# A change to a kernel

A Trainium2 kernel in raw Bass. Each change is traced through the code before it is run; then its result is given, and at the end why.

## The inputs

From the reference program:

~~~python
D_MODEL = 1024
BATCH = 1
SEQ = 1024
DEPTH = 1
N_MEM = 256
RWKV_HEAD = 64
RWKV_WIDTH = D_MODEL
RWKV_HEADS = RWKV_WIDTH // RWKV_HEAD
DECAY_LORA = 64
AAA_LORA = 64
VRES_LORA = 32
RWKV_GN_EPS = 64e-5
CONV_WIDTH = D_MODEL
CONV_KERNEL = 31
LN_EPS = 1e-5
MEM_HEADS = 4
MEM_WIDTH = D_MODEL
MEM_HEAD_DIM = MEM_WIDTH // MEM_HEADS
N_BRANCH = 3
RMS_EPS = 1e-6
SHIFT_SIZES = (RWKV_WIDTH, RWKV_WIDTH, RWKV_WIDTH, DECAY_LORA, AAA_LORA)
REST_SIZES = (RWKV_WIDTH, 2 * CONV_WIDTH, CONV_WIDTH, MEM_WIDTH, MEM_WIDTH, N_BRANCH * D_MODEL)
RWKV_SHIFT = sum(SHIFT_SIZES)
N_IN = RWKV_SHIFT + sum(REST_SIZES)
_first_inputs = first_inputs
_narrow_inputs = first_inputs
DEPTH_2 = 2
GLA_HEADS = 4
GLA_DK = 32
GLA_DV = 64
GLA_RANK = 16
GLA_GATE_TEMP = 16.0
DIFF_HEADS = 4
DIFF_HD = 64
DIFF_DV = 2 * DIFF_HD
HGRN_HEADS = 4
HGRN_DK = 64
HGRN_DV = 64
CHUNK = 16
Q_BLOCK = 128
ROPE_THETA = 10000.0
EPS = 1e-6
F_FLOOR = 1e-30
GLA_W = GLA_HEADS * GLA_DV
IN_W = sum(IN_SIZES)
def setup_inputs(seed=0):
    out = dict(first_inputs(seed))
    for name, value in second_inputs(seed + 1).items():
        if name != "x":
            out[name + "_2"] = value
    return out
def setup_inputs(seed=0):
    import zlib
    import numpy as np
    out = dict(_drawn_inputs(seed))
    spreads = {}
    factors = {'norm_pre_2': 2.986,
     'norm_post_2': 6.221,
     'gla_wa2_fwd_2': 7.369,
     'gla_ba_fwd_2': 8.0,
     'gla_wa2_bwd_2': 7.09,
     'gla_ba_bwd_2': 8.0,
     'gla_norm_2': 8.0,
     'diff_lq1_2': 8.0,
     'diff_lk1_2': 8.0,
     'diff_lq2_2': 6.663,
     'diff_lk2_2': 8.0,
     'diff_norm_2': 8.0,
     'hgrn_lb_logits_2': 7.618,
     'hgrn_norm_2': 8.0}
    for name, (base, spread) in spreads.items():
        noise = np.random.default_rng([zlib.crc32(name.encode()), seed]).standard_normal(out[name].shape)
        drawn = base * np.exp(spread * noise) if base else spread * noise
        out[name] = __import__('jax').numpy.asarray(drawn.astype(out[name].dtype))
    for name, factor in factors.items():
        out[name] = (out[name] * factor).astype(out[name].dtype)
    return out
~~~

## The kernel

This version passes the check below. Parts that the changes do not touch are left out, as marked.

~~~python
import numpy as np
import concourse.bass as bass
from concourse import mybir
S = 1024
D = 1024
NMEM = 256
CB = 64
NCH = S // CB
NT = 8
C05 = float(np.exp(-0.5))
CONV_K = 31
VECS = {}
def vec_layout():
    at = 0
    for name, n in [("g_norm", 8), ("mu_shift", 25), ("w0", 8), ("a0", 8), ("k_k", 8), ("k_a", 8),
                    ("r_k", 8), ("gn_g", 8), ("gn_b", 8), ("b_glu", 16), ("b_dw", 8), ("ln_g", 8),
                    ("ln_b", 8), ("b_proj_conv", 8), ("g_mem_norm", 8), ("g_final", 8), ("w_dw", 31 * 8),
                    ("norm_pre_2", 16), ("norm_post_2", 16), ("gla_ba_fwd_2", 2), ("gla_ba_bwd_2", 2),
                    ("gla_norm_2", 2), ("diff_norm_2", 2), ("hgrn_lb_logits_2", 4), ("hgrn_norm_2", 2),
                    ("eps", 4)]:
        VECS[name] = at
        at += n
    return at
NV = vec_layout()
OM = NV
NVX = NV + 25
# ... lines 27 to 30 left out
class Program:
    def __init__(self, nc, ctx):
        self.nc, self.ctx = nc, ctx
        self.q = {e: [] for e in ("pe", "act", "dve", "pool", "sp")}
        self.sem = {e: ctx.enter_context(nc.semaphore(f"s_{e}")) for e in ("pe", "act", "dve", "pool")}
        self.n = {e: 0 for e in self.q}
        self.nd = 0
    def mark(self, name):
        self.part = name
    def dsem(self):
        self.nd += 1
        return [self.ctx.enter_context(self.nc.semaphore(f"s_dma{self.nd}")), 0]
    def op(self, e, fn, waits=(), sig=True):
        waits = list(flat(waits))
        if e in ("act", "dve", "pool") and self.n[e]:
            waits.append((e, self.n[e]))
        if sig:
            self.n[e] += 1
        self.q[e].append((fn, waits, (self.sem[e], 1) if sig else None))
        return (e, self.n[e])
    def dma(self, out, in_, ds, waits=(), e="sp"):
        ds[1] += 16
        self.q[e].append((lambda e: e.dma_start(out, in_), list(flat(waits)), (ds[0], 16)))
        return (ds[0], ds[1])
    def play(self, e, eng):
        seen = {}
        for fn, waits, inc in self.q[e]:
            for s, v in waits:
                sem = self.sem[s] if isinstance(s, str) else s
                key = s if isinstance(s, str) else id(s)
                if seen.get(key, 0) < v:
                    eng.wait_ge(sem, v)
                    seen[key] = v
            ins = fn(eng)
            if inc:
                ins.then_inc(*inc)
def flat(x):
    if x is None:
        return
    if isinstance(x, tuple) and len(x) == 2 and isinstance(x[1], int):
        yield x
        return
    for y in x:
        yield from flat(y)
class Ring:
    def __init__(self, items):
        self.items = items
        self.ready = [(i, []) for i in range(len(items))]
    def take(self):
        i, free = self.ready.pop(0)
        return i, self.items[i], free
    def give(self, i, *toks):
        self.ready.append((i, list(flat(toks))))
class Banks:
    def __init__(self, psum, first, n):
        self.psum = psum
        self.ready = [(first + i, []) for i in range(n)]
    def one(self):
        names = [i for i, _ in self.ready]
        lone = [x for x in self.ready if x[0] ^ 1 not in names]
        i, free = (lone or self.ready)[0]
        self.ready = [x for x in self.ready if x[0] != i]
        return (i,), self.psum[:, 512 * i:512 * i + 512], free
    def pair(self):
        names = [i for i, _ in self.ready]
        at = [max(names.index(i), names.index(i ^ 1)) for i in names if i ^ 1 in names]
        i = names[min(at)] & ~1
        free = [x for x in self.ready if x[0] & ~1 == i]
        self.ready = [x for x in self.ready if x[0] & ~1 != i]
        return (i, i + 1), self.psum[:, 512 * i:512 * i + 1024], [t for _, t in free]
    def give(self, who, *toks):
        self.ready += [(i, list(flat(toks))) for i in who]
class Slots:
    def __init__(self, banks, two):
        self.take = banks.pair if two else banks.one
        self.give = banks.give
def run(g):
    try:
        while True:
            next(g)
    except StopIteration as e:
        return e.value
class Filler:
    def __init__(self, g):
        self.g, self.live, self.owed = g, True, 0.0
    def step(self, n=1.0):
        self.owed += n
        while self.owed >= 1 and self.live:
            self.owed -= 1
            try:
                next(self.g)
            except StopIteration:
                self.live = False
    def finish(self):
        while self.live:
            self.step()
def weave(main, *fillers):
    for _ in main:
        for f, n in fillers:
            f.step(n)
def build(nc, ctx, A, out):
    f32 = mybir.dt.float32
    i32 = mybir.dt.int32
    ALU = mybir.AluOpType
    ACT = mybir.ActivationFunctionType
    AX = mybir.AxisListType
    MUL, ADD, SUB, MAX, MIN = ALU.mult, ALU.add, ALU.subtract, ALU.max, ALU.min
    P = Program(nc, ctx)
    NW = 5
    W0, CST = 32768, 32768 + NW * 1024
    TMP, TOP = CST + (NVX + NC1 + 3) // 4 * 4, 52992
    arena = ctx.enter_context(nc.sbuf_tensor("arena", [128, TOP], f32))
    psum = ctx.enter_context(nc.psum_tensor("psum", [128, 4096], f32))
    maskt = ctx.enter_context(nc.sbuf_tensor("maskt", [128, 2], i32))
    def sl(o, n):
        return arena[:, o:o + n]
    def cols3(ap, a):
        return ap.rearrange("p (a b) -> p a b", a=a)
    HT = cols3(sl(0, 8192), 8)
    BA = cols3(sl(8192, 8192), 8)
    BB = cols3(sl(16384, 8192), 8)
    BC = cols3(sl(24576, 8192), 8)
# ... lines 153 to 155 left out
    def V(name, i=0, rows=None):
        c = VECS[name] + i
        return vec[:, c:c + 1] if rows is None else vec[rows[0]:rows[1], c:c + 1]
    EPS6, EPSGN, EPSLN, L12 = (V("eps", i) for i in range(4))
    ident = cst[:, C_ID:C_ID + 128]
    ones = cst[:, C_ONE:C_ONE + 128]
# ... lines 162 to 167 left out
    wring = Ring([sl(W0 + 1024 * i, 1024) for i in range(NW)])
    wsem = [P.dsem() for _ in range(NW)]
    lower, upper = Banks(psum, 0, 4), Banks(psum, 4, 4)
    big, sm = Slots(lower, True), Slots(upper, False)
    def mm(o, l, r, start, stop, waits=(), sig=False):
        return P.op("pe", lambda e: e.matmul(o, l, r, start=start, stop=stop), waits, sig)
    def tr(o, i, waits=(), sig=False, idn=None):
        idn = ident if idn is None else idn
        return P.op("pe", lambda e: e.matmul(o, i, idn, start=True, stop=True, is_transpose=True), waits, sig)
    def act(o, i, f, waits=(), bias=0.0, scale=1.0, acc=None):
        return P.op("act", lambda e: e.activation(o, i, f, bias=bias, scale=scale, accum_out=acc), waits)
    def tt(o, a, b, op, waits=(), e="dve"):
        return P.op(e, lambda g: g.tensor_tensor(o, a, b, op), waits)
    def stt(o, a, s, b, op0, op1, waits=()):
        return P.op("dve", lambda g: g.scalar_tensor_tensor(o, a, s, b, op0, op1), waits)
    def ts(o, a, s1, s2, op0, op1=None, waits=(), e="dve"):
        if op1 is None:
            return P.op(e, lambda g: g.tensor_scalar(o, a, s1, None, op0), waits)
        return P.op(e, lambda g: g.tensor_scalar(o, a, s1, s2, op0, op1), waits)
    def cp(o, a, waits=(), e="dve"):
        return P.op(e, lambda g: g.tensor_copy(o, a), waits)
    def fill(o, v, waits=(), e="pool"):
        return P.op(e, lambda g: g.memset(o, v), waits)
    d0 = P.dsem()
    t_x = P.dma(BC, A["x"], P.dsem())
    t_c = [P.dma(vec[:, 0:NV], A["vecs"], d0), P.dma(cst, A["cst"], d0)]
    t_c = t_c[-1]
    mu = vec[:, VECS["mu_shift"]:VECS["mu_shift"] + 25]
    t_om = ts(vec[:, OM:OM + 25], mu, -1.0, 1.0, MUL, ADD, t_c)
    def load_w(src, n=1024):
        i, ap, free = wring.take()
        t = P.dma(ap[:, 0:n], src, wsem[i], free)
        return i, ap[:, 0:n], t
    def proj(src, rhs, t_rhs, n=S, m=128, kt=8, deep=2, big=big):
        wi, wap, tw = load_w(src, kt * m)
        w3 = wap.rearrange("p (k c) -> p k c", k=kt)
        bi, ps, free = big.take()
        first = [tw, free, t_rhs]
        q = 0
        for h in range((n + 511) // 512):
            c0, c1 = h * 512, min(n, h * 512 + 512)
            for k in range(kt):
                t = mm(ps[0:m, c0:c1], w3[:, k, :], rhs[:, k, c0:c1], k == 0, k == kt - 1, first,
                       sig=(c1 == n and k == kt - 1))
                first = ()
                q += 1
                if q % deep == 0:
                    yield
        wring.give(wi, t)
        return bi, ps[0:m, 0:n], t
    def proj_tok(src, lhs, t_lhs, ntt, dst, tw_extra=(), big=big):
        wi, wap, tw = load_w(src)
        w3 = wap.rearrange("p (k c) -> p k c", k=8)
        bi, ps, free = big.take()
        first = [tw, free, t_lhs]
        for j in range(ntt):
            for k in range(8):
                t = mm(ps[:, 128 * j:128 * j + 128], lhs[:, k, 128 * j:128 * j + 128], w3[:, k, :],
                       k == 0, k == 7, first, sig=(j == ntt - 1 and k == 7))
                first = ()
            yield
        wring.give(wi, t)
        t = act(dst, cols3(ps[:, 0:128 * ntt], ntt), ACT.Copy, [t, tw_extra])
        big.give(bi, t)
        return t
    def ones_sum(src, t_src, n, mat, big=big):
        bi, ps, free = big.take()
        for k, s in enumerate(src):
            for h in range((n + 511) // 512):
                c0, c1 = h * 512, min(n, h * 512 + 512)
                t = mm(ps[:, c0:c1], mat, s[:, c0:c1], k == 0, k == len(src) - 1,
                       [free, t_src[k], t_c], sig=True)
        return bi, ps[:, 0:n], t
    def rms_stat(src, t_src, n, tmp, t_tmp, dst, t_dst=(), big=big):
        bi, ps, free = big.take()
        bufs = [tmp[:, 0:n], tmp[:, n:2 * n]]
        used = [t_tmp, t_tmp]
        for k in range(8):
            b = bufs[k % 2]
            ta = act(b, src(k), ACT.Square, [t_src, used[k % 2]])
            for h in range((n + 511) // 512):
                c0, c1 = h * 512, min(n, h * 512 + 512)
                t = mm(ps[:, c0:c1], ones, b[:, c0:c1], k == 0, k == 7, [ta, free, t_c], sig=True)
            used[k % 2] = t
            yield
        t = act(dst, ps[:, 0:n], ACT.Sqrt, [t, t_dst], bias=EPS6, scale=1.0 / D)
        big.give(bi, t)
        t = P.op("dve", lambda e: e.reciprocal(dst, dst), t)
        return t, used
    P.mark('rms1')
    R0 = TMP
    t_r, _ = run(rms_stat(lambda k: BC[:, k, :], [t_x, t_c], S, sl(R0, 2048), (), sl(R0 + 2048, 1024)))
    t_h = []
    for k in range(8):
        t_h.append(stt(HT[:, k, :], BC[:, k, :], V("g_norm", k), sl(R0 + 2048, 1024), MUL, MUL, [t_r, t_c]))
    t_h = t_h[-1]
    P.mark('rwkv')
    LB = 16384
    G = sl(LB, 4096).rearrange("p (n h c) -> p n h c", n=NCH, h=2)
    X = sl(LB + 4096, 1024)
    XT = sl(LB + 5120, 1024)
    Y = sl(LB + 6144, 1024)
    BON = [sl(LB + 7168, 1024), sl(TMP + 11264, 1024)]
    UV = sl(LB + 8192, 2048).rearrange("p (n h c) -> p n h c", n=NCH, h=2)
    BT = cols3(sl(LB + 10240, 2048), NCH)
    AR = sl(LB + 12288, 2048).rearrange("p (n a c) -> p n a c", n=NCH, a=2)
    BK = sl(LB + 14336, 2048).rearrange("p (n a c) -> p n a c", n=NCH, a=2)
    bk_, br_, bv_, bsg, bcs, ba_, bkn, bkh, bt1 = (sl(TMP + 1024 * i, 1024) for i in range(9))
    lo = sl(TMP + 9216, 1024)
    lw = sl(TMP + 10240, 1024)
    small = TMP + 12288
    Sb = [sl(small, 64), sl(small + 64, 64)]
    Wb = sl(small + 128, 64)
    PC = [sl(small + 192, 16), sl(small + 208, 16)]
    assert small + 224 <= TOP, (small + 224, TOP)
    def ch(ap):
        return cols3(ap, NCH)
    def shifted(ct, dst, t_dst):
        bi, ps, t = yield from proj(A["w_in"][ct], HT, t_h)
        t = act(dst, ps, ACT.Copy, [t, t_dst, t_om], scale=vec[:, OM + ct:OM + ct + 1])
        t = stt(dst[:, 1:S], ps[:, 0:S - 1], V("mu_shift", ct), dst[:, 1:S], MUL, ADD, t)
        big.give(bi, t)
        return t
    t_lw = P.dma(lw, A["lora"], P.dsem(), [t_h])
    t_lo = run(shifted(24, lo, t_h))
    t_lo = act(lo[0:64, :], lo[0:64, :], ACT.Tanh, t_lo)
    YO = [sl(8192, 1024), sl(9216, 1024)]
    osem = [P.dsem(), P.dsem()]
    KINDS = ("o", "cu", "cg", "mg", "q", "g0", "g1", "g2")
    scr = {k: nc.dram_tensor(f"scr_{k}", (8, 128, 1024), f32, kind="Internal").ap() for k in KINDS + ("x",)}
    t_spill = {k: [None] * 8 for k in KINDS}
    stage = Ring([sl(10240 + 1024 * i, 1024) for i in range(4)])
    ssem = [P.dsem() for _ in range(4)]
    U = sl(14336, 1056)
    t_z = fill(U[:, 0:32], 0.0)
    C = {"u": (), "taps": None}
    def spill(kind, ct, i, t):
        t_spill[kind][ct] = P.dma(scr[kind][ct], stage.items[i], ssem[i], [t], e="act")
        stage.give(i, t_spill[kind][ct])
    def taps(ct, t):
        i, acc, free = stage.take()
        t = ts(acc, U[:, 2:2 + S], V("w_dw", ct), V("b_dw", ct), MUL, ADD, [t, free])
        for j in range(1, CONV_K):
            yield
            t = stt(acc, U[:, 2 + j:2 + j + S], V("w_dw", 8 * j + ct), acc, MUL, ADD, t)
        C["u"] = t
        spill("cu", ct, i, t)
    def side():
        for ct in range(NT):
            bi, ps, t = yield from proj(A["w_in"][41 + ct], HT, t_h)
            i, sg, free = stage.take()
            t_s = act(sg, ps, ACT.Sigmoid, [t, free], bias=V("b_glu", 8 + ct))
            big.give(bi, t_s)
            bi, ps, t = yield from proj(A["w_in"][33 + ct], HT, t_h)
            if C["taps"]:
                C["taps"].finish()
            t = stt(U[:, 32:32 + S], ps, V("b_glu", ct), sg, ADD, MUL, [t, t_s, t_z, C["u"]])
            big.give(bi, t)
            stage.give(i, t)
# ... lines 327 to 339 left out
    E = {"O": [(), ()], "v": (), "v_read": 0, "k": (), "r": (), "late": (), "AR": (), "BK": (), "BON": [(), ()], "PC": [(), ()]}
    def early(ct):
        t_k = yield from shifted(8 + ct, bk_, E["k"])
        t_sq = act(bt1, bk_, ACT.Square, [t_k, E["late"]], scale=V("k_k", ct))
        bi, ps, t = ones_sum([bt1], [t_sq], S, blk)
        yield
        t = ts(bt1, ps, 1e-24, None, MAX, waits=t)
        big.give(bi, t)
        t = act(bt1, bt1, ACT.Ln, t, scale=2.0 ** 24)
        t = act(bt1, bt1, ACT.Exp, t, bias=L12, scale=-0.5)
        t_kn = stt(bkn, bk_, V("k_k", ct), bt1, MUL, MUL, t)
        for half, b0, dst in ((0, "w0", bsg), (64, "a0", ba_)):
            bi, ps, free = big.take()
            for h in range(2):
                t = mm(ps[:, 512 * h:512 * h + 512], lw[half:half + 64, 128 * ct:128 * ct + 128],
                       lo[half:half + 64, 512 * h:512 * h + 512], True, True, [free, t_lw, t_lo], sig=True)
            yield
            t = act(dst, ps, ACT.Sigmoid, [t, E["late"]], bias=V(b0, ct))
            big.give(bi, t)
            if half == 0:
                t_sg = t
        t_a = t
        t_cs = P.op("dve", lambda e: e.tensor_tensor_scan(bcs, rst, bsg, 0.0, MUL, ADD), [t_sg, E["late"]])
        t_ex = tt(bsg, bcs, bsg, SUB, t_cs, e="pool")
        t_pc = act(PC[ct % 2].unsqueeze(2), ch(bcs)[:, :, CB - 1:CB], ACT.Exp, [t_cs, E["PC"][ct % 2]], scale=-C05)
        t_r = yield from shifted(ct, br_, E["r"])
        t1 = ts(bt1, ba_, 1.0, V("k_a", ct), SUB, MUL, [t_a, t_kn])
        t_kh = stt(bkh, bt1, 1.0, bk_, ADD, MUL, t1)
        t_ka = tt(ba_, ba_, bkn, MUL, [t1, t_kn], e="pool")
        t = stt(bt1, br_, V("r_k", ct), bkh, MUL, MUL, t_kh)
        assert E["v_read"] == ct
        t_v = yield from shifted(16 + ct, bv_, E["v"])
        bi, ps, t_b = ones_sum([bt1], [t], S, blk)
        yield
        t_bon = tt(BON[ct % 2], ps, bv_, MUL, [t_b, t_v, E["BON"][ct % 2]])
        big.give(bi, t_bon)
        E["part"] = (t_b, t_cs, t_ex, t_kh, t_kn, t_r, t_ka, t_v, t_bon, t_pc)
        yield
    def early2(ct):
        t_b, t_cs, t_ex, t_kh, t_kn, t_r, t_ka, t_v, t_bon, t_pc = E["part"]
        t = act(bt1, bcs, ACT.Exp, [t_b, t_cs], scale=-C05)
        t_ar = tt(AR[:, :, 1, :], ch(br_), ch(bt1), MUL, [t, t_r, E["AR"]])
        E["r"] = t_ar
        t = act(bk_, bsg, ACT.Exp, [t_ex, t_kh, t_kn], scale=-C05)
        t_ar = stt(AR[:, :, 0, :], ch(bkn), -1.0, ch(bk_), MUL, MUL, t)
        E["k"] = t_ar
        yield
        t = act(bt1, bcs, ACT.Exp, t_ar, scale=C05)
        for lo_, hi_, sb_, e_ in ((0, 64, 0, "pool"), (64, 128, 1, "dve")):
            rr = slice(lo_, hi_)
            ta = tt(BK[rr, :, sb_, :], ch(ba_)[rr], ch(bt1)[rr], MUL, [t, t_ka, E["BK"]], e=e_)
            tb = tt(BK[rr, :, 1 - sb_, :], ch(bkh)[rr], ch(bt1)[rr], MUL, [t, t_kh, E["BK"]], e=e_)
            t_ar = [t_ar, tb]
        E["late"] = t_ar
        E["tok"] = dict(ab=t_ar, v=t_v, bon=t_bon, pc=t_pc)
        yield
    def late(ct, T):
        for g in range(4):
            two = [sm.take() for h in range(2)]
# ... lines 399 to 411 left out
        t_x = cp(ch(X), id64.unsqueeze(1).to_broadcast([128, NCH, 64]), E.get("X"), e="pool")
# ... lines 413 to 439 left out
            def half(ap, j):
                return ap.rearrange("p (b two m) -> p b two m", two=2, m=m)[:, :, j, :]
# ... lines 442 to 547 left out
        E["y"] = (t_o, t_y)
    def late2(ct, T):
        Yo = YO[ct % 2]
        t_o, t_y = E["y"]
        bi, ps, t = ones_sum([Yo], [t_o], S, blk)
        yield
        t_c0 = stt(Yo, ps, -1.0 / 64, Yo, MUL, ADD, [t])
        big.give(bi, t_c0)
        t = act(Y, Yo, ACT.Square, [t_c0, E["Y"]])
        bi, ps, t = ones_sum([Y], [t], S, blk)
        yield
        t = act(X, ps, ACT.Ln, [t, t_y], bias=EPSGN, scale=1.0 / 64)
        big.give(bi, t)
        t = act(X, X, ACT.Exp, t, scale=-0.5)
        t = tt(Yo, Yo, X, MUL, [t, t_c0], e="pool")
        t_n = act(Yo, Yo, ACT.Identity, t, bias=V("gn_b", ct), scale=V("gn_g", ct))
        t_n = tt(Yo, Yo, BON[ct % 2], ADD, [t_n, T["bon"]], e="pool")
        E["BON"][ct % 2] = t_n
        bi, ps, t = yield from proj(A["w_in"][25 + ct], HT, t_h)
        t = act(X, ps, ACT.Sigmoid, [t, t_n])
        t = tt(X, ps, X, MUL, t)
        big.give(bi, t)
        E["o"] = tt(Yo, Yo, X, MUL, [t, t_n])
        E["O"][ct % 2] = t_spill["o"][ct] = P.dma(scr["o"][ct], Yo, osem[ct % 2], [E["o"]], e="act")
        E["Y"] = [E["Y"], t_n]
        E["X"] = E["o"]
        yield
    run(early(0))
    run(early2(0))
    other = Filler(side())
    def tap_steps(main):
        for n, _ in enumerate(main):
            if C["taps"] and n % 5 < 2:
                C["taps"].step()
            yield
    for ct in range(NT):
        T = E["tok"]
        if ct + 1 < NT:
            ahead = Filler(early(ct + 1))
            weave(tap_steps(late(ct, T)), (ahead, 0.5), (other, 0.7))
            ahead.finish()
            ahead = Filler(early2(ct + 1))
            weave(tap_steps(late2(ct, T)), (ahead, 1), (other, 0.5))
            ahead.finish()
        else:
            weave(tap_steps(late(ct, T)), (other, 1.0))
            weave(tap_steps(late2(ct, T)), (other, 1.0))
    other.finish()
    t_e = E["o"]
    t_q1 = [t_e, t_spill["o"], C["u"]]
    P.mark("merge")
    YA = BB
    grid = Ring([sl(TMP + 1024 * i, 1024) for i in range(4)])
    gsem = [P.dsem() for _ in range(4)]
    yt = [None] * 8
    def fetch(kind, ct, waits=()):
        i, ap, free = grid.take()
        return i, ap, P.dma(ap, scr[kind][ct], gsem[i], [free, t_spill[kind][ct], waits])
    def merge(b, w, src, t_src, bias=None):
        for ct in range(NT):
            gi, g, tg = fetch(f"g{b}", ct, t_q1)
            bi, ps, t = yield from proj(A[w][ct], src, t_src)
            if b == 0:
                t = tt(YA[:, ct, :], ps, g, MUL, [t, tg])
                big.give(bi, t)
            else:
                if bias is not None:
                    t = stt(g, ps, V(bias, ct), g, ADD, MUL, [t, tg])
                else:
                    t = tt(g, ps, g, MUL, [t, tg])
                big.give(bi, t)
                t = tt(YA[:, ct, :], YA[:, ct, :], g, ADD, [t, yt[ct]], e="pool")
            grid.give(gi, t)
            yt[ct] = t
    d_o = P.dsem()
    for ct in range(NT):
        t_o = P.dma(BA[:, ct, :], scr["o"][ct], d_o, [t_q1, t_spill["o"][ct]])
    first = merge(0, "w_proj_rwkv", BA, t_o)
    UC = HT
    CT = [sl(TMP + 4096 + 1024 * i, 1024) for i in range(3)]
    K1 = {}
    def conv_norm():
        dc = P.dsem()
        for ct in range(NT):
            t = P.dma(UC[:, ct, :], scr["cu"][ct], dc, [t_q1, t_spill["cu"][ct]])
        t_u = [t] * 8
        bi, ps, t = ones_sum([UC[:, k, :] for k in range(8)], t_u, S, ones)
        yield
        for ct in range(NT):
            t_u[ct] = stt(UC[:, ct, :], ps, -1.0 / D, UC[:, ct, :], MUL, ADD, [t])
        big.give(bi, t_u[-1])
        bi, ps, free = big.take()
        used = [t_q1, t_q1]
        for ct in range(NT):
            ta = act(CT[ct % 2], UC[:, ct, :], ACT.Square, [t_u[ct], used[ct % 2]])
            for h in range(2):
                c = slice(512 * h, 512 * h + 512)
                t = mm(ps[:, c], ones, CT[ct % 2][:, c], ct == 0, ct == 7, [ta, free], sig=True)
            used[ct % 2] = t
            yield
        rs = CT[2]
        t = act(rs, ps, ACT.Sqrt, [t, t_q1], bias=EPSLN, scale=1.0 / D)
        big.give(bi, t)
        t_r = P.op("dve", lambda e: e.reciprocal(rs, rs), t)
        sfree = [used, used]
        for ct in range(NT):
            a_, s_ = UC[:, ct, :], CT[ct % 2]
            gi, g, tg = fetch("cg", ct, t_q1)
            t = tt(a_, a_, rs, MUL, [t_r])
            t_l = act(a_, a_, ACT.Identity, t, bias=V("ln_b", ct), scale=V("ln_g", ct))
            t = act(s_, a_, ACT.Sigmoid, [t_l, sfree[ct % 2]])
            t_l = tt(a_, a_, s_, MUL, t, e="pool")
            t = tt(a_, a_, g, MUL, [tg, t_l], e="pool")
            grid.give(gi, t)
            sfree[ct % 2] = t
            yield
        K1["u"] = t
    ahead = Filler(conv_norm())
    weave(first, (ahead, 0.5))
    ahead.finish()
    P.mark("merge1")
    MT = sl(24576, 2048).rearrange("p (k m) -> p k m", k=8)
    KM = sl(24576 + 2048, 2048).rearrange("p (k m) -> p k m", k=8)
    VM = sl(24576 + 4096, 2048).rearrange("p (j c) -> p j c", j=2)
    PT = sl(24576 + 6144, 2048).rearrange("p (j t) -> p j t", j=2)
    M0 = TMP + 7168
    PR = [sl(M0 + 2048 + 256 * i, 256) for i in range(4)]
    ST = sl(M0 + 2048 + 1024, 64)
# ... lines 676 to 679 left out
    def memory():
        t_mm = P.dma(MT, A["mem"], P.dsem(), [t_q1])
        t_r, _ = yield from rms_stat(lambda k: MT[:, k, :], [t_mm], NMEM, sl(M0, 512), t_q1, sl(M0 + 512, 256), big=wide)
        for k in range(8):
            t_mt = stt(MT[:, k, :], MT[:, k, :], V("g_mem_norm", k), sl(M0 + 512, 256), MUL, MUL, [t_r])
        for ct in range(8):
            bi, ps, t = yield from proj(A["w_mem_kv"][ct], MT, t_mt, n=NMEM, big=wide)
            t_km = act(KM[:, ct, :], ps, ACT.Copy, [t, t_q1])
            wide.give(bi, t_km)
        for ct in range(8):
# ... lines 690 to 693 left out
        for h in range(4):
# ... lines 695 to 709 left out
            def turn(b, t):
                i, ps, free = tiny.take()
                for j in range(2):
                    tp = tr(ps[:, 128 * j:128 * j + 128], PR[b % 4][:, 128 * j:128 * j + 128], [free, t], sig=(j == 1))
                pfree[b % 4] = tp
                t = act(PT[:, :, 128 * b:128 * b + 128], cols3(ps[:, 0:256], 2), ACT.Copy, [tp, ptfree, t_q1])
                tiny.give(i, t)
                return t
# ... lines 718 to 727 left out
            for j in range(2):
                ct = 2 * h + j
                gi, g, tg = fetch("mg", ct, t_q1)
                bi, ps, free = wide.take()
                for hf in range(2):
                    c = slice(512 * hf, 512 * hf + 512)
                    for k in range(2):
                        t = mm(ps[:, c], VM[:, k, 128 * ct:128 * ct + 128], PT[:, k, c], k == 0, k == 1,
                               [free, t_pt, t_vm], sig=True)
                t_att = tt(BA[:, ct, :], ps, g, MUL, [tg, t, K2["o"]])
# ... lines 738 to 742 left out
    K2["o"] = yt[-1]
    ahead = Filler(memory())
    weave(merge(1, "w_proj_conv", UC, t_u0, "b_proj_conv"), (ahead, 1.7))
    ahead.finish()
    P.mark("merge2")
    run(merge(2, "w_proj_mem", BA, K2["att"]))
    t_m = list(yt)
    t_x = P.dma(BC, A["x"], P.dsem(), [t_m])
    t_y = list(yt)
    t_xs = [None] * 8
    for ct in range(NT):
        bi, ps, t = run(proj(A["w_out"][ct], YA, t_y))
        t_xs[ct] = tt(BC[:, ct, :], ps, BC[:, ct, :], ADD, [t, t_x])
        big.give(bi, t_xs[ct])
    t_r, us = run(rms_stat(lambda k: BC[:, k, :], t_xs, S, sl(TMP, 2048), t_xs[-1], sl(TMP + 2048, 1024), t_xs[-1]))
    for ct in range(NT):
        t_xs[ct] = stt(BC[:, ct, :], BC[:, ct, :], V("g_final", ct), sl(TMP + 2048, 1024), MUL, MUL, [t_r, us])
    t_x = t_xs[-1]
    P.mark('b2')
    T2 = TMP
    cos, sin = sl(T2, 1024), sl(T2 + 1024, 1024)
    maskf = sl(T2 + 2048, 1024)
    wa2 = sl(T2 + 3072, 256)
    lamv = sl(T2 + 3328, 256)
    sc = sl(T2 + 3584, 64)
    F0 = T2 + 3712
    masks = [maskf[:, 128 * i:128 * i + 128].bitcast(i32) for i in range(8)]
    d2 = P.dsem()
    P.dma(sl(T2, 2048), A["cst2"], d2, [t_x])
    t_c2 = P.dma(maskf.bitcast(i32), A["masks"], d2, [t_x])
    XR = BC
    last = t_x
    VT = sl(20480, 2048)
    AT = sl(16384, 4096)
    TT = [sl(22528, 512), sl(23040, 512)]
    qq = sl(23552, 1024)
    QF = [sl(25600, 1024), sl(24576, 1024)]
    KG = [sl(26624, 1024), sl(27648, 1024)]
    GG = [sl(28672, 1024), sl(29696, 1024)]
    ks = sl(30720, 1024)
    qk0, qk1 = sl(F0, 1024), sl(F0 + 1024, 1024)
    EX = [sl(F0 + 2048 + 1024 * i, 1024) for i in range(3)]
    WT = [sl(F0 + 5120, 1024), sl(31744, 1024)]
    VD = [cols3(sl(F0 + 6144, 1024), 8), cols3(sl(F0 + 7168, 1024), 8)]
    ST = sl(F0 + 8192, 64)
    assert F0 + 8256 <= TOP
    xsem = P.dsem()
    def scan(L, w_in2, start, t_h, t_lb, t_sm, lbv, omlb, done):
        big, one = Slots(lower, True), Slots(lower, False)
        at_free = start
        fr = start
        for tile in range(3):
            gla = tile == 0
            nh, dk = (4, 32) if gla else (2, 64)
            hx = 0 if gla else tile - 1
            V3 = cols3(VT, 8)
            for i, ct in enumerate((2, 3) if gla else (28 + hx,)):
                t_vt = yield from proj_tok(w_in2[ct], HT, t_h, 8, V3[:, :, 128 * i:128 * i + 128], fr, big=big)
            if gla:
                bi, ps, t = yield from proj(w_in2[0], HT, t_h, big=big)
                t_q = act(qq, ps, ACT.Copy, [t, fr], scale=32 ** -0.5)
                big.give(bi, t_q)
                bi, ps, t = yield from proj(w_in2[1], HT, t_h, big=big)
                t_k = [act(KG[0], ps, ACT.Copy, [t, fr])]
                t_k.append(act(KG[1], ps, ACT.Copy, [t, fr]))
                big.give(bi, t_k)
                bi, ps, t = yield from proj(A["w_ga"][L], HT, t_h, m=32, big=big)
                ga = ks[0:32, :]
                t_ga = act(ga, ps, ACT.Copy, [t, fr])
                big.give(bi, t_ga)
                t_g = []
                for d in range(2):
                    bi, ps, free = big.take()
                    for h in range(2):
                        c = slice(512 * h, 512 * h + 512)
                        t = mm(ps[:, c], wa2[0:32, 128 * d:128 * d + 128], ga[:, c], True, True,
                               [free, t_ga, t_sm], sig=True)
                    z = GG[d]
                    ab = QF[d]
                    t = ts(z, ps, V("gla_ba_fwd_2" if d == 0 else "gla_ba_bwd_2", L), None, ADD, waits=[t, fr])
                    big.give(bi, t)
                    yield
# ... lines 825 to 831 left out
            else:
# ... lines 833 to 836 left out
                for d in range(2):
# ... lines 838 to 840 left out
                    big.give(bi, tb)
                    t_k.append(ts(KG[d], KG[d], omlb[:, hx:hx + 1], None, MUL, waits=[ta, t_lb]))
                    t = ts(GG[d], GG[d], omlb[:, hx:hx + 1], lbv[:, hx:hx + 1], MUL, ADD, waits=[tb, t_lb])
                    t_g.append(ts(GG[d], GG[d], 1e-30, None, MAX, waits=t))
                t_ab = ()
# ... lines 846 to 865 left out
                def hv(ap, j):
                    return ap.rearrange("p (b two m) -> p b two m", two=2, m=m)[:, :, j, :]
# ... lines 868 to 894 left out
                    def bc(j):
                        return Th[:, :, j:j + 1].to_broadcast([128, nb, m])
# ... lines 897 to 904 left out
            KK = [qq, ks]
            SA = [GG[0][:, 0:512], GG[1][:, 0:512]]
# ... lines 907 to 937 left out
            for pr_ in range(nh // 2):
                ot = pr_ if gla else 6 + hx
                bi, ps, free = big.take()
                for c in range(8):
                    cc = slice(128 * c, 128 * c + 128)
                    for hh in range(2):
                        h = 2 * pr_ + hh
                        r = slice(dk * h, dk * h + dk)
                        o_ = ps[64 * hh:64 * hh + 64, cc]
                        mm(o_, V3[:, c, 64 * h:64 * h + 64], AT[:, 1024 * h + 128 * c:1024 * h + 128 * c + 128],
                           True, False, [free, t_at, t_vt])
                        for d in range(2):
                            t = mm(o_, SA[d][r, 64 * c:64 * c + 64], QF[d][r, cc], False, d == 1,
                                   [t_st[d], t_qf[d]], sig=True)
                    if c % 2:
# ... lines 953 to 956 left out
                sq_ = KG[pr_]
                t2 = act(sq_, mo, ACT.Square, [t])
                yield
                bi, ps, t2 = ones_sum([sq_], [t2], S, blk, big=big)
                t2 = act(sq_, ps, ACT.Ln, t2, bias=EPS6, scale=1.0 / 64)
                big.give(bi, t2)
                t2 = act(sq_, sq_, ACT.Exp, t2, scale=-0.5)
                nw = V("gla_norm_2" if gla else "hgrn_norm_2", L)
                t2 = stt(mo, mo, nw, sq_, MUL, MUL, t2)
                bi, ps, t3 = yield from proj(w_in2[(4 + pr_) if gla else 30 + hx], HT, t_h, big=big)
                t3 = act(sq_, ps, ACT.Sigmoid, [t3, t2])
                t3 = tt(sq_, ps, sq_, MUL, t3)
                big.give(bi, t3)
                t_mix = tt(mo, mo, sq_, MUL, [t3, t2])
            fr = [t_mix, t]
            at_free = t
        done["scan"] = fr
    def diff(L, w_in2, start, t_h, t_lam, lam_init, done):
        big, one = Slots(upper, True), Slots(upper, False)
        efree, wfree, vfree = [start, start, start], [start, start], [start, start]
        qfree = start
        for h in range(4):
            vd = VD[h % 2]
            t_vt = yield from proj_tok(w_in2[14 + h], HT, t_h, 8, vd, vfree[h % 2], big=big)
            qs, tq = EX[0], EX[1]
            for src, dst in ((6 + h, qk0), (10 + h, qk1)):
                bi, ps, t = yield from proj(w_in2[src], HT, t_h, big=big)
                t_q = act(qs, ps, ACT.Copy, [t, efree, qfree])
                big.give(bi, t_q)
                yield
                bi, ps, free = big.take()
                for hf in range(2):
                    c = slice(512 * hf, 512 * hf + 512)
                    t = mm(ps[:, c], perm, qs[:, c], True, True, [free, t_q], sig=True)
                ta = tt(tq, ps, sin, MUL, [t, t_c2])
                big.give(bi, ta)
                tb = tt(dst, qs, cos, MUL, [t_q, t_c2, qfree], e="pool")
                t_qk = tt(dst, dst, tq, ADD, [ta, tb])
                efree = [t_qk, t_qk, efree[2]]
            mo = BA[:, 2 + h, :]
            def scores(qt):
                z = qt % 2
                st = ST[:, 16 * z:16 * z + 16]
                for c in range(2):
                    ei = z if c == 0 else 2
                    bi, ps, free = big.take()
                    r = slice(64 * c, 64 * c + 64)
                    for hf in range(2):
                        cc = slice(512 * hf, 512 * hf + 512)
                        t = mm(ps[:, cc], qk0[r, 128 * qt:128 * qt + 128], qk1[r, cc], True, True,
                               [free, t_qk], sig=True)
                    t_sc = t
# ... lines 1009 to 1019 left out
                return t, t_sc
            def values(qt, t):
                z = qt % 2
                for g in range(2):
                    i, ps, free = one.take()
                    for s_ in range(4):
                        k = 4 * g + s_
                        tp = tr(ps[:, 128 * s_:128 * s_ + 128], EX[z][:, 128 * k:128 * k + 128], [free, t],
                                sig=(s_ == 3))
                    t_w = act(WT[z][:, 512 * g:512 * g + 512], ps, ACT.Copy, [tp, wfree[z]])
                    one.give(i, t_w)
                    yield
                efree[z] = tp
                i, ps, free = one.take()
                for k in range(8):
                    t = mm(ps[:, 0:128], vd[:, k, :], WT[z][:, 128 * k:128 * k + 128],
                           k == 0, k == 7, [free, t_w, t_vt], sig=(k == 7))
                wfree[z] = t
                t_mo = act(mo[:, 128 * qt:128 * qt + 128], ps[:, 0:128], ACT.Copy, [t, start])
                one.give(i, t_mo)
                yield
                return t_mo, t
            due = None
            for qt in range(8):
                t, t_sc = yield from scores(qt)
                if due:
                    yield from values(*due)
                due = (qt, t)
            t_mo, vfree[h % 2] = yield from values(*due)
            b_ = EX[0]
            t2 = act(b_, mo, ACT.Square, [t_mo, efree])
            yield
            bi, ps, t2 = ones_sum([b_], [t2], S, ones, big=big)
            t2 = act(b_, ps, ACT.Ln, t2, bias=EPS6, scale=1.0 / 128)
            big.give(bi, t2)
            t2 = act(b_, b_, ACT.Exp, t2, scale=-0.5)
            t2 = stt(mo, mo, V("diff_norm_2", L), b_, MUL, MUL, t2)
            bi, ps, t3 = yield from proj(w_in2[18 + h], HT, t_h, big=big)
            t3 = act(b_, ps, ACT.Sigmoid, [t3, t2])
            t3 = stt(b_, ps, 1.0 - lam_init, b_, MUL, MUL, t3)
            big.give(bi, t3)
            t_mix = tt(mo, mo, b_, MUL, [t3, t2])
            efree = [t_mix, efree[1], efree[2]]
            qfree = t_sc
        done["diff"] = [t_mix, wfree, vfree, efree]
    for L in range(2):
        lam_init = 0.8 - 0.6 * float(np.exp(-0.3 * L))
        w_in2 = A["w_in_2"][L]
        dl = P.dsem()
        P.dma(wa2[0:32, :], A["wa2"][L], dl, [last])
        t_sm = P.dma(lamv, A["lam"][L], dl, [last])
        t_r, us = run(rms_stat(lambda k: XR[:, k, :], t_xs, S, sl(F0, 2048), last, sl(F0 + 2048, 1024), last))
        for k in range(8):
            t_h = stt(HT[:, k, :], XR[:, k, :], V("norm_pre_2", 8 * L + k), sl(F0 + 2048, 1024), MUL, MUL, [t_r, us])
        lp = sl(F0 + 3072, 128)
        t = tt(cols3(lp, 2), lamv.rearrange("p (a two c) -> p a two c", a=2, two=2)[:, :, 0, :],
               lamv.rearrange("p (a two c) -> p a two c", a=2, two=2)[:, :, 1, :], MUL, [t_sm, t_h])
        t = P.op("dve", lambda e: e.reduce_sum(sc[:, 0:2], cols3(lp, 2), AX.X), [t])
        t = act(sc[:, 2:4], sc[:, 0:2], ACT.Exp, t)
        t = tt(sc[:, 4:5], sc[:, 2:3], sc[:, 3:4], SUB, t)
        t_lam = ts(sc[:, 4:5], sc[:, 4:5], lam_init, -1.0, ADD, MUL, t)
        lb = VECS["hgrn_lb_logits_2"]
        l0, l1 = vec[:, lb:lb + 2], vec[:, lb + 2:lb + 4]
        m_, e0_, e1_, z_ = (sc[:, 8 + 2 * i:10 + 2 * i] for i in range(4))
        t = tt(m_, l0, l1, MAX, t_lam)
        t = tt(e0_, l0, m_, SUB, t)
        t = tt(e1_, l1, m_, SUB, t)
        t = act(sc[:, 10:14], sc[:, 10:14], ACT.Exp, t)
        t = tt(z_, e0_, e1_, ADD, t)
        t = P.op("dve", lambda e: e.reciprocal(z_, z_), t)
        t = tt(e0_, e0_, z_, MUL, t)
        t = tt(e1_, e1_, z_, MUL, t)
        lbv, omlb = sc[:, 20:22], sc[:, 22:24]
        if L == 0:
            t = tt(lbv, e0_, e0_, SUB, t)
        else:
            t = tt(lbv, e0_, e1_, ADD, t)
            t = tt(lbv, lbv, e0_, SUB, t)
        t_lb = ts(omlb, lbv, -1.0, 1.0, MUL, ADD, t)
        for ct in range(NT):
            t_xo = P.dma(scr["x"][ct], XR[:, ct, :], xsem, [t_h, t_xs])
        P.mark("mix%d" % L)
        done = {}
        here = [last, t_lam, t_xo, t_h]
        ahead = Filler(scan(L, w_in2, here, t_h, t_lb, t_sm, lbv, omlb, done))
        weave(diff(L, w_in2, here, t_h, t_lam, lam_init, done), (ahead, 1.0))
        ahead.finish()
        t_mix = [done["scan"], done["diff"]]
        for ct in range(NT):
            t_xs[ct] = P.dma(XR[:, ct, :], scr["x"][ct], xsem, [t_mix, t_xo])
        t_xs = [t_xs[-1]] * 8
        P.mark("out%d" % L)
        t_yo = [None] * 8
        for ct in range(NT):
            bi, ps, t = run(proj(A["w_out_2"][L][ct], BA, t_mix))
            t_yo[ct] = act(HT[:, ct, :], ps, ACT.Copy, [t, t_h])
            big.give(bi, t_yo[ct])
        t_r, us = run(rms_stat(lambda k: HT[:, k, :], t_yo, S, sl(F0, 2048), [t_mix, t], sl(F0 + 2048, 1024), [t_mix, t]))
        for ct in range(NT):
            t = stt(HT[:, ct, :], HT[:, ct, :], V("norm_post_2", 8 * L + ct), sl(F0 + 2048, 1024), MUL, MUL, [t_r, us])
            t_xs[ct] = tt(XR[:, ct, :], XR[:, ct, :], HT[:, ct, :], ADD, [t, t_xs[ct]], e="pool")
        last = [t_xs[-1], t]
    dout = P.dsem()
    for ct in range(NT):
        t = P.dma(out[:, ct, :], XR[:, ct, :], dout, [t_xs[ct]])
    P.q["sp"].append((lambda e: e.nop(), [t], None))
    with nc.Block() as block:
        @block.sync
        def _(e):
            P.play("sp", e)
        @block.tensor
        def _(e):
            P.play("pe", e)
        @block.vector
        def _(e):
            P.play("dve", e)
        @block.scalar
        def _(e):
            P.play("act", e)
        @block.gpsimd
        def _(e):
            P.play("pool", e)
def constants():
    p = np.arange(128)
    c1 = np.zeros((128, NC1), np.float32)
    c1[:, C_ID:C_ID + 128] = np.eye(128)
    c1[:, C_ONE:C_ONE + 128] = 1.0
    c1[:, C_BLK:C_BLK + 128] = (p[:, None] // 64 == p[None] // 64)
    c1[:, C_PERM:C_PERM + 128] = (p[:, None] == (p[None] ^ 32))
    s, t = p[:, None] % 64, np.arange(64)[None]
    c1[:, C_GM:C_GM + 64] = s < t
    c1[:, C_GM + 64:C_GM + 128] = s <= t
    c1[:, C_ID64:C_ID64 + 64] = s == t
    for i in range(6):
        m = 1 << i
# ... lines 1155 to 1167 left out
def tiles(w):
    k, n = w.shape
    return np.ascontiguousarray(w.reshape(8, 128, n // 128, 128).transpose(2, 1, 0, 3).reshape(n // 128, 128, 1024))
def chan(a):
    t = a.shape[0]
    return np.ascontiguousarray(a.T.reshape(8, 128, t).transpose(1, 0, 2))
def kernel(**inputs):
# ... lines 1175 to 1177 left out
    I = {k: np.asarray(v) for k, v in inputs.items()}
    f = np.float32
    def cols(a):
        return a.reshape(-1, 128).T
    c1, c2, mk = constants()
    vecs = np.zeros((128, NV), f)
    def put(name, a):
        vecs[:, VECS[name]:VECS[name] + a.shape[1]] = a
# ... lines 1186 to 1209 left out
    A, feed = {}, {}
    for name, a in arrays.items():
        a = np.ascontiguousarray(a)
        feed[f"in_{name}"] = a
        A[name] = nc.dram_tensor(f"in_{name}", a.shape, mybir.dt.from_np(a.dtype), kind="ExternalInput").ap()
    out = nc.dram_tensor("out_0", (128, 8, S), mybir.dt.float32, kind="ExternalOutput").ap()
# ... lines 1216 to 1221 left out
~~~

## The check

Each version is built for the chip and then run in the instruction-level simulator with its race detector on. The run must end, and the outputs must be finite and agree with the reference within bounds. A version can fail by a data race, a semaphore race, a deadlock, NaN or inf, wrong values, a read of memory that it has not written, or a refusal by the build. The simulator fills memory that was never written with NaN and refuses most reads of bytes that still belong to an earlier tile. The race detector takes semaphore waits and drains, with what follows from them, as order. Queue order serves between TensorE's matmuls and transposes, except in the row-tile case below; on another engine it does not order a compute instruction's write after an earlier compute instruction's read, whatever the distance. It also counts as data races, when nothing orders them, two engines on one PSUM bank and 32-partition quadrant, reads included; two matmuls from different row tiles of one tiling mode into one bank and quadrant; and two Pool instructions in which different Q7 cores both read or both write the same 16 partitions, the cores being counted from each operand's start partition. A wait on an engine's compute instruction covers its earlier compute instructions. Most reads of SBUF or PSUM bytes last written under another tensor's name are refused, padding included.

## Change 1, to the kernel above

~~~diff
--- before.py
+++ after.py
@@ -189,11 +189,13 @@
     def fill(o, v, waits=(), e="pool"):
         return P.op(e, lambda g: g.memset(o, v), waits)
     d0 = P.dsem()
-    t_x = P.dma(BC, A["x"], P.dsem())
     t_c = [P.dma(vec[:, 0:NV], A["vecs"], d0), P.dma(cst, A["cst"], d0)]
     t_c = t_c[-1]
+    t_x = [P.dma(BC[:, k, :], A["x"][:, k, :], P.dsem()) for k in range(8)]
     mu = vec[:, VECS["mu_shift"]:VECS["mu_shift"] + 25]
     t_om = ts(vec[:, OM:OM + 25], mu, -1.0, 1.0, MUL, ADD, t_c)
+    def part(t, k):
+        return t[k] if isinstance(t, list) and len(t) == 8 else t
     def load_w(src, n=1024):
         i, ap, free = wring.take()
         t = P.dma(ap[:, 0:n], src, wsem[i], free)
@@ -202,12 +204,12 @@
         wi, wap, tw = load_w(src, kt * m)
         w3 = wap.rearrange("p (k c) -> p k c", k=kt)
         bi, ps, free = big.take()
-        first = [tw, free, t_rhs]
+        first = [tw, free]
         q = 0
         for h in range((n + 511) // 512):
             c0, c1 = h * 512, min(n, h * 512 + 512)
             for k in range(kt):
-                t = mm(ps[0:m, c0:c1], w3[:, k, :], rhs[:, k, c0:c1], k == 0, k == kt - 1, first,
+                t = mm(ps[0:m, c0:c1], w3[:, k, :], rhs[:, k, c0:c1], k == 0, k == kt - 1, [first, part(t_rhs, k)],
                        sig=(c1 == n and k == kt - 1))
                 first = ()
                 q += 1
@@ -219,11 +221,11 @@
         wi, wap, tw = load_w(src)
         w3 = wap.rearrange("p (k c) -> p k c", k=8)
         bi, ps, free = big.take()
-        first = [tw, free, t_lhs]
+        first = [tw, free]
         for j in range(ntt):
             for k in range(8):
                 t = mm(ps[:, 128 * j:128 * j + 128], lhs[:, k, 128 * j:128 * j + 128], w3[:, k, :],
-                       k == 0, k == 7, first, sig=(j == ntt - 1 and k == 7))
+                       k == 0, k == 7, [first, part(t_lhs, k)], sig=(j == ntt - 1 and k == 7))
                 first = ()
             yield
         wring.give(wi, t)
@@ -244,23 +246,22 @@
         used = [t_tmp, t_tmp]
         for k in range(8):
             b = bufs[k % 2]
-            ta = act(b, src(k), ACT.Square, [t_src, used[k % 2]])
+            ta = act(b, src(k), ACT.Square, [part(t_src, k), used[k % 2]])
             for h in range((n + 511) // 512):
                 c0, c1 = h * 512, min(n, h * 512 + 512)
                 t = mm(ps[:, c0:c1], ones, b[:, c0:c1], k == 0, k == 7, [ta, free, t_c], sig=True)
             used[k % 2] = t
             yield
-        t = act(dst, ps[:, 0:n], ACT.Sqrt, [t, t_dst], bias=EPS6, scale=1.0 / D)
+        t = act(dst, ps[:, 0:n], ACT.Ln, [t, t_dst], bias=EPS6, scale=1.0 / D)
         big.give(bi, t)
-        t = P.op("dve", lambda e: e.reciprocal(dst, dst), t)
+        t = act(dst, dst, ACT.Exp, t, scale=-0.5)
         return t, used
     P.mark('rms1')
     R0 = TMP
-    t_r, _ = run(rms_stat(lambda k: BC[:, k, :], [t_x, t_c], S, sl(R0, 2048), (), sl(R0 + 2048, 1024)))
+    t_r, _ = run(rms_stat(lambda k: BC[:, k, :], t_x, S, sl(R0, 2048), (), sl(R0 + 2048, 1024)))
     t_h = []
     for k in range(8):
         t_h.append(stt(HT[:, k, :], BC[:, k, :], V("g_norm", k), sl(R0 + 2048, 1024), MUL, MUL, [t_r, t_c]))
-    t_h = t_h[-1]
     P.mark('rwkv')
     LB = 16384
     G = sl(LB, 4096).rearrange("p (n h c) -> p n h c", n=NCH, h=2)
@@ -288,7 +289,7 @@
         t = stt(dst[:, 1:S], ps[:, 0:S - 1], V("mu_shift", ct), dst[:, 1:S], MUL, ADD, t)
         big.give(bi, t)
         return t
-    t_lw = P.dma(lw, A["lora"], P.dsem(), [t_h])
+    t_lw = P.dma(lw, A["lora"], P.dsem(), t_h)
     t_lo = run(shifted(24, lo, t_h))
     t_lo = act(lo[0:64, :], lo[0:64, :], ACT.Tanh, t_lo)
     YO = [sl(8192, 1024), sl(9216, 1024)]
@@ -584,10 +585,10 @@
         T = E["tok"]
         if ct + 1 < NT:
             ahead = Filler(early(ct + 1))
-            weave(tap_steps(late(ct, T)), (ahead, 0.5), (other, 0.7))
+            weave(tap_steps(late(ct, T)), (ahead, 0.55), (other, 0.58))
             ahead.finish()
             ahead = Filler(early2(ct + 1))
-            weave(tap_steps(late2(ct, T)), (ahead, 1), (other, 0.5))
+            weave(tap_steps(late2(ct, T)), (ahead, 1), (other, 0.58))
             ahead.finish()
         else:
             weave(tap_steps(late(ct, T)), (other, 1.0))
@@ -646,9 +647,9 @@
             used[ct % 2] = t
             yield
         rs = CT[2]
-        t = act(rs, ps, ACT.Sqrt, [t, t_q1], bias=EPSLN, scale=1.0 / D)
+        t = act(rs, ps, ACT.Ln, [t, t_q1], bias=EPSLN, scale=1.0 / D)
         big.give(bi, t)
-        t_r = P.op("dve", lambda e: e.reciprocal(rs, rs), t)
+        t_r = act(rs, rs, ACT.Exp, t, scale=-0.5)
         sfree = [used, used]
         for ct in range(NT):
             a_, s_ = UC[:, ct, :], CT[ct % 2]
@@ -754,9 +755,11 @@
         bi, ps, t = run(proj(A["w_out"][ct], YA, t_y))
         t_xs[ct] = tt(BC[:, ct, :], ps, BC[:, ct, :], ADD, [t, t_x])
         big.give(bi, t_xs[ct])
-    t_r, us = run(rms_stat(lambda k: BC[:, k, :], t_xs, S, sl(TMP, 2048), t_xs[-1], sl(TMP + 2048, 1024), t_xs[-1]))
+    t_r, us = run(rms_stat(lambda k: BC[:, k, :], t_xs, S, sl(TMP, 2048), t_m, sl(TMP + 2048, 1024), t_m))
+    xsem = P.dsem()
     for ct in range(NT):
         t_xs[ct] = stt(BC[:, ct, :], BC[:, ct, :], V("g_final", ct), sl(TMP + 2048, 1024), MUL, MUL, [t_r, us])
+        t_xo = P.dma(scr["x"][ct], BC[:, ct, :], xsem, [t_xs[ct]])
     t_x = t_xs[-1]
     P.mark('b2')
     T2 = TMP
@@ -786,7 +789,6 @@
     VD = [cols3(sl(F0 + 6144, 1024), 8), cols3(sl(F0 + 7168, 1024), 8)]
     ST = sl(F0 + 8192, 64)
     assert F0 + 8256 <= TOP
-    xsem = P.dsem()
     def scan(L, w_in2, start, t_h, t_lb, t_sm, lbv, omlb, done):
         big, one = Slots(lower, True), Slots(lower, False)
         at_free = start
@@ -973,7 +975,7 @@
         done["scan"] = fr
     def diff(L, w_in2, start, t_h, t_lam, lam_init, done):
         big, one = Slots(upper, True), Slots(upper, False)
-        efree, wfree, vfree = [start, start, start], [start, start], [start, start]
+        efree, wfree, vfree = [start, start, start], [start, [start, t_xo]], [start, start]
         qfree = start
         for h in range(4):
             vd = VD[h % 2]
@@ -1069,8 +1071,9 @@
         P.dma(wa2[0:32, :], A["wa2"][L], dl, [last])
         t_sm = P.dma(lamv, A["lam"][L], dl, [last])
         t_r, us = run(rms_stat(lambda k: XR[:, k, :], t_xs, S, sl(F0, 2048), last, sl(F0 + 2048, 1024), last))
+        t_h = [None] * 8
         for k in range(8):
-            t_h = stt(HT[:, k, :], XR[:, k, :], V("norm_pre_2", 8 * L + k), sl(F0 + 2048, 1024), MUL, MUL, [t_r, us])
+            t_h[k] = stt(HT[:, k, :], XR[:, k, :], V("norm_pre_2", 8 * L + k), sl(F0 + 2048, 1024), MUL, MUL, [t_r, us])
         lp = sl(F0 + 3072, 128)
         t = tt(cols3(lp, 2), lamv.rearrange("p (a two c) -> p a two c", a=2, two=2)[:, :, 0, :],
                lamv.rearrange("p (a two c) -> p a two c", a=2, two=2)[:, :, 1, :], MUL, [t_sm, t_h])
@@ -1096,29 +1099,29 @@
             t = tt(lbv, e0_, e1_, ADD, t)
             t = tt(lbv, lbv, e0_, SUB, t)
         t_lb = ts(omlb, lbv, -1.0, 1.0, MUL, ADD, t)
-        for ct in range(NT):
-            t_xo = P.dma(scr["x"][ct], XR[:, ct, :], xsem, [t_h, t_xs])
         P.mark("mix%d" % L)
         done = {}
-        here = [last, t_lam, t_xo, t_h]
-        ahead = Filler(scan(L, w_in2, here, t_h, t_lb, t_sm, lbv, omlb, done))
+        here = [last, t_lam, t_h]
+        ahead = Filler(scan(L, w_in2, [here, t_xo], t_h, t_lb, t_sm, lbv, omlb, done))
         weave(diff(L, w_in2, here, t_h, t_lam, lam_init, done), (ahead, 1.0))
         ahead.finish()
         t_mix = [done["scan"], done["diff"]]
         for ct in range(NT):
             t_xs[ct] = P.dma(XR[:, ct, :], scr["x"][ct], xsem, [t_mix, t_xo])
-        t_xs = [t_xs[-1]] * 8
+        t_xl = t_xs[-1]
         P.mark("out%d" % L)
         t_yo = [None] * 8
         for ct in range(NT):
             bi, ps, t = run(proj(A["w_out_2"][L][ct], BA, t_mix))
             t_yo[ct] = act(HT[:, ct, :], ps, ACT.Copy, [t, t_h])
             big.give(bi, t_yo[ct])
-        t_r, us = run(rms_stat(lambda k: HT[:, k, :], t_yo, S, sl(F0, 2048), [t_mix, t], sl(F0 + 2048, 1024), [t_mix, t]))
+        t_r, us = run(rms_stat(lambda k: HT[:, k, :], t_yo, S, sl(F0, 2048), t_mix, sl(F0 + 2048, 1024), t_mix))
         for ct in range(NT):
             t = stt(HT[:, ct, :], HT[:, ct, :], V("norm_post_2", 8 * L + ct), sl(F0 + 2048, 1024), MUL, MUL, [t_r, us])
-            t_xs[ct] = tt(XR[:, ct, :], XR[:, ct, :], HT[:, ct, :], ADD, [t, t_xs[ct]], e="pool")
-        last = [t_xs[-1], t]
+            t_xs[ct] = tt(XR[:, ct, :], XR[:, ct, :], HT[:, ct, :], ADD, [t, t_xl], e=("dve", "pool")[ct % 2])
+            if L == 0:
+                t_xo = P.dma(scr["x"][ct], XR[:, ct, :], xsem, [t_xs[ct]])
+        last = [t_xs[-2:], t]
     dout = P.dsem()
     for ct in range(NT):
         t = P.dma(out[:, ct, :], XR[:, ct, :], dout, [t_xs[ct]])
~~~

### Trace

1. Hunks in order.
- x load: one DMA becomes eight, each with its own semaphore, queued after vecs and cst. `part(t, k)` is new.
- `proj`, `proj_tok`: matmul k waits `part(t_rhs, k)`.
- `rms_stat`: Square k waits `part(t_src, k)`. Sqrt and DVE reciprocal become Ln and Exp(-0.5) on ACT.
- rms1: `t_h` stays a list of 8, and `t_c` leaves the source tokens.
- `t_lw` waits the list.
- Weave rates 0.5/0.7 and 0.5 become 0.55/0.58 and 0.58.
- `conv_norm`: the same Ln/Exp change on `CT[2]`.
- Final norm of block 1: scratch waits `t_m`, and x is stored to `scr["x"]` there on `xsem`.
- `diff`: `t_xo` guards only `WT[1]`. `scan` starts from `[here, t_xo]`.
- End of layer: `t_xl`, scratch waits `t_mix`, adds alternate DVE/Pool, store for L=0, and `last` takes two `t_xs` tokens.

2. x load. `BC[:, k, :]` is [128,1024], and `A["x"][:, k, :]` matches the 3-D form that `chan` and `out` use. The line that gives `A["x"]` its array is left out. Semaphores rise by seven to roughly forty, of the 256 on the core, of which some are reserved. Square k waits `t_x[k]` at 16, the full count. DVE's `stt` reads BC[k] after `t_r`, an ACT token later than all eight Squares, so every load is covered.

3. Does ACT read `EPS6` before vecs lands? Square has only the immediate bias 0.0. Ln waits the last matmul, and `mm(... [ta, free, t_c], sig=True)` waited d0 at 32, which is both loads. That closes it.

4. `part`: which 8-long lists reach it? They are `t_x`, `t_h`, `t_xs`, `t_yo` and `t_y = list(yt)`. Each entry k belongs to slice k of the operand. A token is a tuple, so it is returned whole; `[t_mm]` and `t_mix` (length 2) are too. `t_u0` and `K2["att"]` are assigned in omitted lines; their form is not printed.

5. `proj` by hand with `t_h`: k=0 waits [tw, free, t_h[0]], k=3 waits [(), t_h[3]], k=7 waits t_h[7] and then stops. Half 2 adds nothing through `seen`. The signalled last matmul follows all eight waits on the PE queue, so a consumer of `t` inherits the whole of `t_h`. `flat(())` yields nothing. In `proj_tok`, j=0 meets the same eight waits.

6. Writes over TMP after rms1: `bk_`, `br_` and `bv_` overlay the squares and rstd. The first ACT write to `lo` waits `t_dst = t_h`, all eight. ACT has therefore passed every DVE read of rstd before `early(0)` writes. The `lw` DMA waits all eight too.

7. Ln/Exp. `act(dst, dst, ACT.Exp, t, scale=-0.5)` reads what Ln wrote; `op` adds ACT's own latest token, and `t` is that token. The value is (ms+eps)^-0.5, the same function. The argument is at least 1e-6, and the passing code already uses this form with `EPS6`. The skill's ScalarE page measures exp errors of at most 165 ULP, about 2e-5 relative. The bank goes back with Ln's token, its last reader. In `conv_norm`, DVE overwrites `a_` after `t_r`, later than all ACT Squares.

8. Weave rates. Tokens are read from `E` while building, so order matters. `early(ct+1)` yields 8 (k) + 1 + 2 + 8 (r) = 19 times before `assert E["v_read"] == ct`. The 20th step meets it at late step 40 at rate 0.5, and at step 37 at 0.55 (37·0.55 = 20.35). The place in `late` that raises `v_read` is left out, so whether it lies before step 37 cannot be printed here. The overwrite of `bv_` is protected by that assertion: a miss would stop the build, not race silently.

9. Do the rates overrun `lower`'s two pairs? `early` and `side` each hold one pair across a yield in the printed lines. `late2` holds one beside `side`, and `early2` takes none. Maximum occupancy does not depend on the rate. Every wait names an already queued token, so reordering makes no cycle.

10. Final norm scratch. TMP..TMP+3072 was grid slots 0..2. Their last accesses are merge 2's DVE multiply and Pool add, and `yt[ct]` is the Pool add waiting on the multiply. `t_m` holds all eight. The `w_out` loop touches only wring, PSUM, YA and BC. Closed.

11. Stores to `scr["x"]`. Store ct waits `t_xs[ct]`, the `stt` that makes BC[ct] final; `xsem` ends at 128 and only 128 is waited. XR is then only read until scan or `WT[1]`. Scan's buffers from 24576 to 31743 start from `fr = start`, which contains `t_xo`. The printed diff buffers lie at F0 and above or in BA, except `WT[1]` at 31744. Its first write, `act(WT[z]..., [tp, wfree[z]])` with z=1, waits `[start, t_xo]`. `t_xo` is a closure variable read when `diff` begins: 128 at L=0, 384 at L=1.

12. Reload: eight DMAs wait `t_mix` and `t_xo`, raising `xsem` to 256. `t_xl` is 256, so both engines wait for every piece. L=0 store 0 issues after DVE's add 0, which waited 256. Could its increments satisfy Pool's pending 256 wait in place of a reload's? No: they exist only once the sum is already 256, so that wait always means the same loads. The store also overwrites `scr["x"][ct]` after all reload reads ended. The total then reaches 384, and L=1's reload waits it.

13. Alternate adds. Even ct runs on DVE, odd on Pool; each waits `t`, the `stt` making HT[ct]. At L=1, Square k waits `t_xs[k]`, so `t_r` covers every Pool read of HT before DVE rewrites it. `last` includes ct=6 (DVE), ct=7 (Pool) and the last `stt`, which is the last reader of rstd and covers readers of wa2 and lamv, those of wa2 through `us`. Partition spans start at 0 and are full, so each Q7 core keeps its own 16.

14. Out scratch waits `t_mix` alone. F0..F0+2047 is qk0/qk1, whose last readers are score matmuls; `wfree` in `done["diff"]` holds later PE tokens. F0+2048 is EX[0], read last by the DVE add-in behind `t_mix`. The dropped PE token guarded only HT and BA reads, not these bytes.

15. Weighing. No printed line shows a fault. The riskiest new access is `WT[1]` over XR[7] while the store may still read it, closed by `[start, [start, t_xo]][1]`, that is `wfree` = `[start, [start, t_xo]]`. The residual risk is the `v_read` assertion at the faster rate, hidden in `late`. The forecast is a pass.

Verdict before the run: it passes the check (chance of passing: 84 in 100).

### Result

The version failed with a data race.

~~~text
RaceCondition: Single-core race (core 0)
WRITE(arena) without proper synchronization with prior op READ(arena) that updates s_dma20 to 224, but this WRITE only waited on s_dma20 >= 208. Both are SDMA packets (numbered per (queue, engine) ring, over the whole run, in the order their producers registered them): prior is packets on HWDGE queue of Activation (qActDynamicHW) engines 0,1,2,3,4,5,6,7,8,9,10,11,12,13,14,15 (#63 on engine 0); current is packets on HWDGE queue of SP (qSPDynamicHW) engines 0,1,2,3,4,5,6,7,8,9,10,11,12,13,14,15 (#112 on engine 0): different DMA queues, and nothing but a waited semaphore orders packets across que [cut]
Prior Instruction I-24524 : ACT DMACopy wait:S[s_dve]>=1130 out=[dt.float32@scr_cu_set+917504:[[1024, 128], [1, 1024]]] in=[dt.float32@arena_set+12288:[[52992, 128], [1, 1024]]] queue=qActDynamicHW mode=Copy oob_is_err=True cce_op=AluOpType.bypass single_packet=False ant_dge_precooked=True  update:S[s_dma20]+=16
Current Instruction I-273 :  SP DMACopy out=[dt.float32@arena_set+12288:[[52992, 128], [1, 1024]]] in=[dt.float32@scr_o_set+524288:[[1024, 128], [1, 1024]]] queue=qSPDynamicHW mode=Copy oob_is_err=True cce_op=AluOpType.bypass single_packet=False ant_dge_precooked=True  update:S[s_dma26]+=16
~~~

## Trying a fix

The prior instruction reads arena column 12288, `stage` slot 2, and stores `scr["cu"][7]`; it raises s_dma20 (the third `ssem`) to 224, the slot's fourteenth spill. The current one, on s_dma26 (`d_o`), loads `scr["o"][4]` into `BA[:, 4, :]`, the same bytes. The message is cut after the queues. `taps` sets `C["u"]` to its last DVE token before `spill` queues the store. Its first write waited the slot's previous spill, 208, so `t_q1` reaches 208 and never 224. The slower `other` rates (0.7 to 0.58) likely moved this spill to the end, past what had covered it. A repair can supply each slot's last release. `stage.ready` holds these after `other.finish()`; adding them to `t_q1` covers every stage slot, and the last side projections' HT reads before `UC` is loaded, keeping the rates.

~~~diff
--- before.py
+++ after.py
@@ -596,5 +596,5 @@
     other.finish()
     t_e = E["o"]
-    t_q1 = [t_e, t_spill["o"], C["u"]]
+    t_q1 = [t_e, t_spill["o"], C["u"], [f for _, f in stage.ready]]
     P.mark("merge")
     YA = BB
~~~

Each `BA` load now waits the last release of all four stage slots, including s_dma20 at 224. The tokens are already queued, so no cycle arises, and each slot's spills follow one another through `free`, so no count is ambiguous. No space or semaphore is added. The remaining risk is a second race hidden by the first, either from the moved side work or in the later norm and reload changes; those chains recount as ordered, so a pass is likely. Chance of passing: 85 in 100.

The patched version passed the check.

The run confirms that the added waits remove the race; the patched version was not run on a chip. The patch cures the fault and keeps the change, giving up overlap where `t_q1` users touch no `stage` slot, such as `fetch`. "the slower `other` rates (0.7 to 0.58)" is half the story: in `late2`, `(other, 0.5)` rose to 0.58. Covering the last side projections' HT reads rests on left-out lines.

## Why change 1 failed

The deciding rule is in the message: "nothing but a waited semaphore orders packets across que". The Trainium skill's page "DMA: Bandwidth & Descriptors" likewise leaves the completion semaphore as the order between two DMAs.

Before the change the conv spill likely stood ahead of the last "o" spill on the Activation rings. Within one ring a later packet's write follows an earlier packet's read, so waiting for "o" covered it; no run shows that order.

A chip could be harmed: the load may overwrite the slot while the spill reads it. The failing version was not run on a chip.

The trace in hindsight. No step visited the place. Steps 8 and 9 took up the weave rates but tested only the `v_read` assertion, bank occupancy and cycles. The rates also decide where the last spills fall relative to `t_spill["o"][7]`, and `other.finish()` may queue some after it. Whether the merge phase waits for every spill the side work issued was not asked, and step 15's "No printed line shows a fault" is false.

The printed code allows the question: `stage` lies inside `BA`, so asking who last reads each slot before a `BA` load writes it leads to an unwaited DMA. The patched version takes its answer from the ring itself.

Step 15 ranked `WT[1]` as the riskiest access and wrongly equated one element of the list with the whole `wfree`; the guard itself holds. Step 14's "DVE add-in" is in fact the multiply `t_mix = tt(mo, mo, b_, MUL, ...)`; its conclusion stands. Its claim that the dropped PE token "guarded only HT and BA reads" is false: that token is later in the PE queue than the score matmuls, so it covered their reads of qk0 and qk1 too, but `wfree` already covers those.

To carry over. When a change alters how fast interleaved generators advance, list the last DMA readers of each shared buffer and check that the next phase waits, directly or through other waits, on their completion tokens. The compute token that started a DMA does not cover its read. A DMA that is later on the same rings does, but only while the new rates keep it later.
